# A change to a kernel

A Trainium2 kernel in raw Bass. Each change is traced through the code before it is run; then its result is given, and at the end why.

## The inputs

From the reference program:

~~~python
D_MODEL = 1024
BATCH = 1
SEQ = 1024
DEPTH = 1
DEC_BATCH = 8
DEC_SEQ = 4
PAST_LEN = 8192
PAGE_SIZE = 128
D_A = D_MODEL // 2
H_A = 4
DK = D_A // H_A
DV = D_A // H_A
D_B = D_MODEL - D_A
POOL_WINDOWS = (2, 4, 8, 16)
POOL_GROUP = D_B // len(POOL_WINDOWS)
POOL_HIST = max(POOL_WINDOWS) - 1
D_MIX = D_A + D_B
D_IN = 4 * D_A + D_B
CHUNK = 64
N_EXPERTS = 32
TOP_K = 4
D_FF = 1024
SWIGLU_LIMIT = 7.0
SWIGLU_ALPHA = 1.702
EPS = 1e-6
kernel_name = "hymba_hgrn2_pool_moe_adaln_step"
_drawn_inputs = setup_inputs
def setup_inputs(seed: int = 0) -> dict:
    key = jax.random.key(seed)
    ks = jax.random.split(key, 24)
    f32 = jnp.float32
    nrm = lambda k, shp, s: jax.random.normal(k, shp, f32) * s
    return {
        "x_prompt": nrm(ks[0], (BATCH, SEQ, D_MODEL), 1.0),
        "x_sample": nrm(ks[1], (DEC_BATCH, DEC_SEQ, D_MODEL), 1.0),
        "state_hgrn": nrm(ks[2], (DEPTH, DEC_BATCH, H_A, DK, DV), 0.5),
        "state_pool": nrm(ks[3], (DEPTH, DEC_BATCH, POOL_HIST, D_B), 1.0),
        "c_prompt": nrm(ks[4], (BATCH, D_MODEL), 1.0),
        "c_sample": nrm(ks[5], (DEC_BATCH, D_MODEL), 1.0),
        "w_ada": nrm(ks[6], (DEPTH, D_MODEL, 6 * D_MODEL), 0.5 * D_MODEL ** -0.5),
        "b_ada": nrm(ks[7], (DEPTH, 6 * D_MODEL), 0.02),
        "norm1": 1.0 + nrm(ks[8], (DEPTH, D_MODEL), 0.02),
        "norm2": 1.0 + nrm(ks[9], (DEPTH, D_MODEL), 0.02),
        "w_in": nrm(ks[10], (DEPTH, D_MODEL, D_IN), D_MODEL ** -0.5),
        "lower_bounds": nrm(ks[11], (DEPTH + 1, D_A), 0.5),
        "hgrn_norm": 1.0 + nrm(ks[12], (DEPTH, H_A, DV), 0.02),
        "w_pool": nrm(ks[13], (DEPTH, len(POOL_WINDOWS), POOL_GROUP, POOL_GROUP), POOL_GROUP ** -0.5),
        "pool_scale": 1.0 + nrm(ks[14], (DEPTH, D_B), 0.1),
        "w_out": nrm(ks[15], (DEPTH, D_MIX, D_MODEL), D_MIX ** -0.5),
        "w_router": nrm(ks[16], (DEPTH, D_MODEL, N_EXPERTS), D_MODEL ** -0.5),
        "b_router": nrm(ks[17], (DEPTH, N_EXPERTS), 0.01),
        "w_gu": nrm(ks[18], (DEPTH, N_EXPERTS, D_MODEL, 2 * D_FF), D_MODEL ** -0.5),
        "b_gu": nrm(ks[19], (DEPTH, N_EXPERTS, 2 * D_FF), 0.02),
        "w_down": nrm(ks[20], (DEPTH, N_EXPERTS, D_FF, D_MODEL), D_FF ** -0.5),
        "b_down": nrm(ks[21], (DEPTH, N_EXPERTS, D_MODEL), 0.02),
        "final_norm": 1.0 + nrm(ks[22], (D_MODEL,), 0.02),
    }
def setup_inputs(seed=0):
    import zlib
    import numpy as np
    out = dict(_drawn_inputs(seed))
    spreads = {}
    factors = {'norm1': 3.156,
     'norm2': 3.0,
     'hgrn_norm': 5.531,
     'b_router': 20.056,
     'b_gu': 8.0,
     'b_down': 42.403,
     'final_norm': 7.897}
    for name, (base, spread) in spreads.items():
        noise = np.random.default_rng([zlib.crc32(name.encode()), seed]).standard_normal(out[name].shape)
        drawn = base * np.exp(spread * noise) if base else spread * noise
        out[name] = __import__('jax').numpy.asarray(drawn.astype(out[name].dtype))
    for name, factor in factors.items():
        out[name] = (out[name] * factor).astype(out[name].dtype)
    return out
~~~

## The kernel

This version passes the check below. Parts that the changes do not touch are left out, as marked.

~~~python
from contextlib import ExitStack
import concourse.bass as bass
from concourse import mybir
F32 = mybir.dt.float32
F32R = mybir.dt.float32r
I32 = mybir.dt.int32
U32 = mybir.dt.uint32
ALU = mybir.AluOpType
ACT = mybir.ActivationFunctionType
AX = mybir.AxisListType.X
P = 128
D = 1024
KT = D // P
# ... lines 14 to 18 left out
NTOK = 1024
NB, TS = 8, 4
NS = NB * TS
TILES = NTOK // P
NT = NTOK + NS
NC = 1 + NB
MODS = 6
SH1, SC1, G1, SH2, SC2, G2 = range(MODS)
E = 32
TOPK = 4
FF = 1024
FT = FF // P
LIMIT = 7.0
# ... lines 32 to 42 stand in the diff
    def __init__(self, nc, phase):
        super().__init__()
        self.nc, self.phase = nc, phase
    def __missing__(self, name):
        self[name] = self.nc.alloc_semaphore(f"{self.phase}_{name}")
        return self[name]
    def clear(self):
        self.nc.clear_and_free_semaphores(list(self.values()))
# ... lines 51 to 53 left out
def modulation(nc, a, scratch):
    NP = MODS * D // 512
    BUF = 3
    s = Signals(nc, "ada")
    with ExitStack() as ctx:
        def sb(name, shape, dt=F32):
            return ctx.enter_context(nc.sbuf_tensor(name, shape, dt))
# ... lines 61 to 63 left out
        c9 = sb("c9", [NC, D])
        sig = sb("sig", [NC, D])
        ident = sb("identa", [P, P])
        cT = sb("cT", [P, KT * NC])
        blank = sb("blank", [P, SLOTS // P, 2], I32)
# ... lines 69 to 73 left out
        def _(sp):
            sp.dma_start(c9[0:1, :], a["c_prompt"]).then_inc(s["c_in"], 16)
            sp.dma_start(c9[1:NC, :], a["c_sample"]).then_inc(s["c_in"], 16)
            with sp.Fori(0, NP // BUF) as i:
                for j in range(BUF):
                    sp.wait_ge(s[f"w_free{j}"], i + 1)
                    sp.wait_ge(s[f"mod_free{j}"], i + 1)
                    cols = bass.ds((i * BUF + j) * 512, 512)
# ... lines 82 to 84 left out
        def _(pool):
# ... lines 86 to 90 left out
            pool.iota(blank[:, :, 1], [[1, SLOTS // P]], base=NT * TOPK, channel_multiplier=SLOTS // P).then_inc(s["blank"], 1)
            pool.wait_ge(s["blank"], 1)
            pool.dma_start(scratch["slots"].rearrange("(p n) c -> p n c", p=P), blank[:, :, :]).then_inc(s["list_out"], 16)
            pool.wait_ge(s["list_out"], 16)
        @block.tensor
        def _(pe):
            for j in range(BUF):
                pe.sem_inc(s[f"w_free{j}"], 1)
# ... lines 99 to 113 left out
        def _(act):
            act.wait_ge(s["c_in"], 32)
            act.activation(sig[:, :], c9[:, :], ACT.Sigmoid).then_inc(s["c_sig"], 1)
            with act.Fori(0, NP // BUF) as i:
                for j in range(BUF):
                    act.wait_ge(s[f"mod{j}"], i + 1)
                    act.dma_start(scratch["mod"][:, bass.ds((i * BUF + j) * 512, 512)], modt[j][:, :]).then_inc(s[f"mod_out{j}"], 16)
# ... lines 121 to 123 left out
        def _(dve):
            for j in range(BUF):
                dve.sem_inc(s[f"mod_free{j}"], 1)
                dve.sem_inc(s[f"mod_out{j}"], 16)
            dve.wait_ge(s["c_sig"], 1)
            dve.tensor_tensor(sig[:, :], sig[:, :], c9[:, :], ALU.mult).then_inc(s["c_silu"], 1)
            dve.wait_ge(s["cT_ps"], 1)
            dve.tensor_copy(cT[:, :], pt[:, 0:KT * NC]).then_inc(s["cT"], 1)
            with dve.Fori(0, NP // BUF) as i:
                for j in range(BUF):
# ... lines 134 to 136 left out
                    dve.tensor_tensor(modt[j][:, :], pm[j][0:NC, :], bada[j][:, :], ALU.add).then_inc(s[f"mod{j}"], 1)
                    dve.engine_nop().then_inc(s[f"mod_free{j}"], 1)
    s.clear()
def mixing(nc, a, scratch, out, keep):
    s = Signals(nc, "mix")
    with ExitStack() as ctx:
        def sb(name, shape, dt=F32):
            return ctx.enter_context(nc.sbuf_tensor(name, shape, dt))
# ... lines 145 to 201 left out
        ic = sb("ic", [P, 16])
# ... lines 203 to 225 left out
        def _(sp):
            sp.dma_start(small[0:2 * H, :], a["lower_bounds"].rearrange("r (h p) -> (r h) p", p=P)).then_inc(s["small_in"], 16)
            sp.dma_start(small[2 * H:3 * H, :], a["pool_scale"].rearrange("o (h p) -> (o h) p", p=P)).then_inc(s["small_in"], 16)
            sp.dma_start(x[:, :], a["norm1"].broadcast_to([P, D])).then_inc(s["rows_in"], 16)
            sp.dma_start(h[:, :], a["norm2"].broadcast_to([P, D])).then_inc(s["rows_in"], 16)
            for dst, m in adds:
                sp.dma_start(dst[:, :], mod[0:1, m * D:(m + 1) * D].broadcast_to([P, D])).then_inc(s["rows_in"], 16)
# ... lines 233 to 243 left out
            def store(t):
                sp.wait_ge(s["x1"], t + 1)
                sp.dma_start(scratch["x1"][bass.ds(t * P, P), :], x[:, :]).then_inc(s["x1_out"], 16)
                sp.wait_ge(s["h2"], 2 * t + 2)
                sp.dma_start(scratch["h2"][bass.ds(t * P, P), :], h[:, :]).then_inc(s["h2_out"], 16)
                sp.wait_ge(s["x1_out"], t * 16 + 16)
                sp.sem_inc(s["met"], 1)
            with sp.Fori(0, TILES - 1) as t:
                store(t)
                sp.dma_start(x[:, :], a["x_prompt"][0, bass.ds(t * P + P, P), :]).then_inc(s["x_in"], 16)
# ... lines 254 to 258 left out
            sp.dma_start(x[0:NS, :], a["norm1"].broadcast_to([NS, D])).then_inc(s["rows_s"], 16)
            sp.dma_start(h[0:NS, :], a["norm2"].broadcast_to([NS, D])).then_inc(s["rows_s"], 16)
            for dst, m in adds:
                for j in range(NB):
                    sp.dma_start(dst[j * TS:(j + 1) * TS, :], mod[1 + j:2 + j, m * D:(m + 1) * D].broadcast_to([TS, D])).then_inc(s["rows_s"], 16)
# ... lines 264 to 270 left out
            sp.dma_start(scratch["x1"][NTOK:NT, :], x[0:NS, :]).then_inc(s["x1_out"], 16)
            sp.wait_ge(s["h2"], 2 * TILES + 2)
            sp.dma_start(scratch["h2"][NTOK:NT, :], h[0:NS, :]).then_inc(s["h2_out"], 16)
# ... lines 274 to 276 left out
            sp.dma_start(scratch["table"], tab_f[:, :]).then_inc(s["tab_out"], 16)
# ... lines 278 to 286 left out
        def pe_tile(pe, t, T, G, blocks, sample):
# ... lines 288 to 294 left out
            for half, bank in enumerate((pA, pB)):
                pe.wait_ge(s["h1"], 2 * t + half + 1)
                for c in range(4):
                    kt = half * 4 + c
# ... lines 299 to 302 left out
            for bank, first, name in ((pF, HW, "f_mm"), (pQ, 0, "q_mm"), (pV, 4 * HW, "v_mm")):
                pe.wait_ge(s[f"w_in{first // HW}"], 16)
# ... lines 305 to 313 left out
            for bank, first, name in ((pI, 2 * HW, "i_mm"), (pG, 3 * HW, "g_mm")):
                pe.wait_ge(s[f"w_in{first // HW}"], 16)
# ... lines 316 to 401 left out
            for half, bank in enumerate((pA, pB)):
                pe.wait_ge(s["h2"], 2 * t + half + 1)
                for c in range(4):
                    kt = half * 4 + c
# ... lines 406 to 435 left out
        def act_route(act, t, T):
            done = t + 1
            act.wait_ge(s["nmax"], done)
            act.activation(sm[0:T, 1:5], top[0:T, 0:TOPK], ACT.Exp, bias=sm[0:T, 0:1], accum_out=sm[0:T, 5:6]).then_inc(s["etop"], 1)
        def act_tile(act, t, T, G, blocks, sample):
# ... lines 441 to 449 left out
            def gates():
                act.wait_ge(s["g_mm"], done)
                act.activation(gs[0:T, :], pG[0:T, :], ACT.Sigmoid).then_inc(s["sgg"], 1)
# ... lines 453 to 455 left out
            act.activation(hT[:, 0:4 * T], pA[:, 0:4 * T], ACT.Copy).then_inc(s["hT_lo"], 1)
# ... lines 457 to 459 left out
            act.activation(sgf[:, 0:n], pF[:, 0:n], ACT.Sigmoid).then_inc(s["sgf"], 1)
            act.wait_ge(s["q_mm"], done)
            act.activation(sgq[:, 0:n], pQ[:, 0:n], ACT.Sigmoid).then_inc(s["sgq"], 1)
# ... lines 463 to 465 left out
            if not sample:
                act.wait_ge(s["carried"], done)
                act.activation(vx[:, :, HIST:HIST + T], pV[:, 0:n].rearrange("p (h t) -> p h t", h=H), ACT.Copy).then_inc(s["vx"], 1)
            act.wait_ge(s["i_mm"], done)
            act.activation(v[0:T, :], pI[0:T, :], ACT.Copy).then_inc(s["v"], 1)
            if sample:
                gates()
                act.activation(vtc, pV[:, 0:n], ACT.Copy).then_inc(s["vtc"], 1)
                act.activation(vxs[:, :, :, HIST:HIST + TS], pV[:, 0:n].rearrange("p (h b t) -> p h b t", h=H, b=NB), ACT.Copy)
                act.wait_ge(s["hist_ps"], 1)
                act.activation(vxs[:, :, :, 0:HIST], pB[:, 0:H * NB * HIST].rearrange("p (h b t) -> p h b t", h=H, b=NB), ACT.Copy).then_inc(s["vx"], 1)
                act.wait_ge(s["vrow_s_ps"], 1)
                act.activation(junk[0:NS, 0:HW], pA[0:NS, :], ACT.Copy).then_inc(s["vrow_s"], 1)
# ... lines 479 to 489 left out
            act.activation(kT[0:T, :], pW[0:T, :], ACT.Copy).then_inc(s["kT"], 1)
# ... lines 491 to 498 left out
            act.activation(rs[0:T, 2:2 + H], ss[0:T, 2:2 + H], ACT.Sqrt, scale=1.0 / P, bias=eps[0:T, :]).then_inc(s["rooto"], 1)
            act.wait_ge(s["oT_ps"], done)
            act.activation(mixT[:, 0:n], pA[:, 0:n], ACT.Copy).then_inc(s["oT"], 1)
# ... lines 502 to 504 left out
            act.activation(hT[:, 0:4 * T], pA[:, 0:4 * T], ACT.Copy).then_inc(s["h2T_lo"], 1)
        @block.scalar
        def _(act):
            act.wait_ge(s["lbd"], 1)
            act.activation(lb[:, :], lbd[:, :], ACT.Sigmoid).then_inc(s["lb"], 1)
# ... lines 510 to 514 left out
            act.activation(junk[:, 0:HW], pB[:, :], ACT.Copy).then_inc(s["vrow"], 1)
# ... lines 516 to 526 left out
        def dve_route(dve, t, T):
            done = t + 1
            dve.wait_ge(s["router_mm"], done)
            dve.tensor_tensor(lg[0:T, :], pI[0:T, 0:E], b_rt[0:T, :], ALU.add).then_inc(s["lg"], 1)
            dve.wait_ge(s["lg"], done)
            dve.sem_inc(s["met"], 1)
# ... lines 533 to 551 left out
            dve.tensor_reduce(chosen[0:T, :], hot[0:T, :].rearrange("p (c e) -> p e c", c=TOPK), AX, ALU.add).then_inc(s["chosen"], 1)
            pd = pdense[0:T, bass.ds(t, 1), :] if not isinstance(t, int) else pdense[0:T, t:t + 1, :]
            dve.tensor_reduce(pos[0:T, :], hotp[0:T, :].rearrange("p (c e) -> p e c", c=TOPK), AX, ALU.add).then_inc(s["pd"], 1)
# ... lines 555 to 558 left out
            dve.tensor_tensor(pos[0:T, :], pB[0:T, 0:E], slot0[0:T, :], ALU.add).then_inc(s["pos"], 1)
            dve.wait_ge(s["pos"], done)
            dve.tensor_tensor(hot[0:T, :].rearrange("p (c e) -> p c e", c=TOPK), hot[0:T, :].rearrange("p (c e) -> p c e", c=TOPK),
                              pos[0:T, :].unsqueeze(1).broadcast_to([T, TOPK, E]), ALU.mult).then_inc(s["hotpos"], 1)
            dve.tensor_tensor(slot0[:, :], slot0[:, :], pB[:, E:2 * E], ALU.add).then_inc(s["rank_used"], 1)
            dve.wait_ge(s["hotpos"], done)
            dve.tensor_reduce(slotf[0:T, :], hot[0:T, :].rearrange("p (c e) -> p c e", c=TOPK), AX, ALU.add).then_inc(s["slotf"], 1)
# ... lines 566 to 570 left out
        def dve_tile(dve, t, T, G, blocks, sample):
# ... lines 572 to 580 left out
            for half in range(2):
# ... lines 582 to 584 left out
                dve.tensor_tensor(h[0:T, cut], h[0:T, cut], add1[0:T, cut], ALU.add).then_inc(s["h1"], 1)
# ... lines 586 to 597 left out
            dve.tensor_tensor_scan(b[:, 0:n], rmask[:, 0:n], lf[:, 0:n], 0.0, ALU.mult, ALU.add).then_inc(s["b"], 1)
            dve.wait_ge(s["b"], done)
            bg = b[:, 0:n].rearrange("p (g c) -> p g c", c=G)
            dve.tensor_tensor(dk[:, 0:n].rearrange("p (g c) -> p g c", c=G), bg[:, :, G - 1:G].broadcast_to([P, n // G, G]), bg, ALU.subtract).then_inc(s["dk"], 1)
# ... lines 602 to 604 left out
            def take(i):
# ... lines 606 to 608 left out
                dve.sem_inc(s["met"], 1)
# ... lines 610 to 613 left out
            for i, B in enumerate(blocks):
# ... lines 615 to 619 left out
                dve.tensor_tensor(dr, right, border.broadcast_to(list(left.shape)), ALU.subtract).then_inc(s["dlev"], 1)
# ... lines 621 to 644 left out
            if sample:
                for j in range(NB):
                    dve.wait_ge(s["S_s_mm"], j + 1)
                    bank = (pG, pF)[j % 2]
                    for m in range(H):
                        c = m * NS + j * TS + TS - 1
                        dve.scalar_tensor_tensor(out=S0[:, j, m, :], in0=S0[:, j, m, :], scalar=eb[:, c:c + 1],
                                                 in1=bank[:, m * P:(m + 1) * P], op0=ALU.mult, op1=ALU.add).then_inc(s["S_s"], 1)
# ... lines 653 to 661 left out
            for half in range(2):
# ... lines 663 to 665 left out
                dve.tensor_tensor(h[0:T, cut], h[0:T, cut], add2[0:T, cut], ALU.add).then_inc(s["h2"], 1)
# ... lines 667 to 669 left out
        def _(dve):
            dve.sem_inc(s["h2_out"], 16)
            dve.sem_inc(s["slotc_free"], 1)
# ... lines 673 to 680 left out
            dve.tensor_tensor(lbd[:, :], cols[:, 0:H], cols[:, H:2 * H], ALU.subtract).then_inc(s["lbd"], 1)
# ... lines 682 to 684 left out
            dve.scalar_tensor_tensor(out=mul1[:, :], in0=mul1[:, :], scalar=1.0, in1=x[:, :], op0=ALU.add, op1=ALU.mult)
            dve.scalar_tensor_tensor(out=mul2[:, :], in0=mul2[:, :], scalar=1.0, in1=h[:, :], op0=ALU.add, op1=ALU.mult).then_inc(s["x_free"], 1)
# ... lines 687 to 689 left out
            with dve.Fori(1, TILES) as t:
                dve_tile(dve, t, P, P, BLOCKS, False)
            dve.wait_ge(s["rows_s"], 16 * (2 + 5 * NB))
            dve.scalar_tensor_tensor(out=mul1[0:NS, :], in0=mul1[0:NS, :], scalar=1.0, in1=x[0:NS, :], op0=ALU.add, op1=ALU.mult)
            dve.scalar_tensor_tensor(out=mul2[0:NS, :], in0=mul2[0:NS, :], scalar=1.0, in1=h[0:NS, :], op0=ALU.add, op1=ALU.mult).then_inc(s["rows_s_set"], 1)
# ... lines 695 to 698 left out
            M = ITEMS + 1
# ... lines 700 to 702 left out
            dve.tensor_tensor(cnt[:, :], slot0[:, :], region0[:, :], ALU.subtract).then_inc(s["im0"], 1)
            dve.wait_ge(s["im0"], 1)
            dve.tensor_scalar(im["m"][:, :], cnt[:, :], 0.0, None, ALU.is_gt).then_inc(s["im0"], 1)
            step = 2
            for c in range(1, -(-(NT - TAIL) // ITEM)):
                dve.tensor_scalar(im["t"][:, :], cnt[:, :], float(c * ITEM + TAIL), None, ALU.is_gt).then_inc(s["im0"], 1)
                step += 1
                dve.wait_ge(s["im0"], step)
                dve.tensor_tensor(im["m"][:, :], im["m"][:, :], im["t"][:, :], ALU.add).then_inc(s["im0"], 1)
                step += 1
                dve.wait_ge(s["im0"], step)
            dve.tensor_tensor_scan(im["cum"][:, :], ones[:, 0:E], im["m"][:, :], 0.0, ALU.mult, ALU.add).then_inc(s["im1"], 1)
            dve.wait_ge(s["im1"], 1)
            dve.tensor_scalar(im["le"][0:M, :], im["cum"][0:M, :], iota_p[0:M, 0:1], None, ALU.is_le).then_inc(s["im1"], 1)
            dve.wait_ge(s["im1"], 2)
            dve.tensor_reduce(ic[0:M, 0:1], im["le"][0:M, :], AX, ALU.add)
            dve.tensor_tensor(im["lem"][0:M, :], im["le"][0:M, :], im["m"][0:M, :], ALU.mult).then_inc(s["im1"], 1)
            dve.wait_ge(s["im1"], 3)
            dve.tensor_reduce(ic[0:M, 1:2], im["lem"][0:M, :], AX, ALU.add)
            dve.tensor_scalar(im["hot"][0:M, :], iota_e[0:M, :], ic[0:M, 0:1], None, ALU.is_equal).then_inc(s["im1"], 1)
            dve.wait_ge(s["im1"], 4)
            dve.tensor_tensor(ic[0:M, 2:3], iota_p[0:M, 0:1], ic[0:M, 1:2], ALU.subtract)
            dve.tensor_tensor(im["hot"][0:M, :], im["hot"][0:M, :], cnt[0:M, :], ALU.mult).then_inc(s["im1"], 1)
            dve.wait_ge(s["im1"], 5)
            dve.tensor_reduce(ic[0:M, 3:4], im["hot"][0:M, :], AX, ALU.add)
            dve.tensor_scalar(ic[0:M, 4:5], ic[0:M, 2:3], float(ITEM), None, ALU.mult).then_inc(s["im1"], 1)
            dve.wait_ge(s["im1"], 6)
# ... lines 730 to 737 stand in the diff
        def pool_route(pool, t, T):
            done = t + 1
            pool.wait_ge(s["slotc"], done)
            pool.sem_inc(s["met"], 1)
            for c in range(TOPK):
                pool.indirect_dma_start(scratch["slots"][:, :], bass.IndirectOffsetOnAxis(ap=slotc[0:T, c:c + 1], axis=0),
                                        entry[0:T, c, :], None).then_inc(s["listed"], 16)
        def pool_listed(pool, t):
            pool.wait_ge(s["listed"], 64 * t + 64)
            pool.sem_inc(s["slotc_free"], 1)
        def pool_tile(pool, t, T, G, blocks, sample):
# ... lines 749 to 753 left out
            pool.sem_inc(s["met"], 1)
            pool.tensor_scalar(k[:, 0:n], f[:, 0:n], -1.0, 1.0, ALU.mult, ALU.add).then_inc(s["k"], 1)
# ... lines 756 to 776 left out
            for g, w in enumerate(WINDOWS):
# ... lines 778 to 783 left out
                pool.tensor_tensor(dst, c[:, :, :, sh:width], c[:, :, :, 0:nw], ALU.add).then_inc(s["win"], 1)
# ... lines 785 to 790 left out
            pool.tensor_tensor(pw1[:, 0:n].rearrange("p (h b t) -> p h b t", h=H, b=nb), wd[:, 0:n].rearrange("p (h b t) -> p h b t", h=H, b=nb),
                               src[:, :, :, HIST:HIST + tt], ALU.subtract).then_inc(s["pool_d"], 1)
            if not sample:
                pool.wait_ge(s["pool_d"], done)
                pool.sem_inc(s["met"], 1)
# ... lines 796 to 817 left out
        def _(pool):
# ... lines 819 to 853 left out
            pool.iota(entries[:, :, :, 0], [[P, TILES + 1], [0, TOPK]], base=0, channel_multiplier=1)
            pool.iota(entries[:, :, :, 1], [[P * TOPK, TILES + 1], [1, TOPK]], base=0, channel_multiplier=TOPK)
# ... lines 856 to 863 left out
            pool.tensor_scalar(slot0[:, :], iota_e[:, :], float(REGION), 0.0, ALU.mult, ALU.add)
            pool.tensor_scalar(region0[:, :], iota_e[:, :], float(REGION), 0.0, ALU.mult, ALU.add)
            for g, w in enumerate(WINDOWS):
                last = pool.tensor_scalar(icnt[:, g, :], wd[:, 0:P], float(w), 1.0, ALU.min, ALU.mult)
# ... lines 868 to 870 left out
            pool.sem_inc(s["carried"], 1)
# ... lines 872 to 874 left out
            prompt_tile(0)
            with pool.Fori(1, TILES) as t:
                prompt_tile(t)
            pool_tile(pool, TILES, NS, TS, BLOCKS_S, True)
            pool_route(pool, TILES, NS)
            pool.wait_ge(s["listed"], 64 * (TILES + 1))
    s.clear()
def experts(nc, a, scratch):
# ... lines 883 to 889 stand in the diff
            return ctx.enter_context(nc.sbuf_tensor(name, shape, dt))
        def ps(name):
            return ctx.enter_context(nc.psum_tensor(name, [P, 512], F32))
        raw = [sb(f"raw{c}", [P, 2, 1024]) for c in range(KT + DN)]
        hi = [sb(f"hi{j}", [P, 2, 512], F32R) for j in range(RING)]
        lo = [sb(f"lo{j}", [P, 2, 512], F32R) for j in range(RING)]
        table = sb("table", [1, (ITEMS + 1) * 3], I32)
        identm = sb("identm", [P, P])
        bgu = sb("bgu", [2 * E, 2 * FF], F32R)
        eye = sb("eye", [2 * E, E])
# ... lines 900 to 905 stand in the diff
        act1 = sb("actm", [P, FF])
        aT = sb("aT", [P, FT, P])
        y = sb("y", [P, D])
        pg = [[ps(f"pg{u}{b}") for b in range(2)] for u in range(2)]
        py = [ps("py0"), ps("py1")]
        pt = [ps("pt0"), ps("pt1")]
        block = ctx.enter_context(nc.Block())
        gu_view = a["w_gu"][0].rearrange("e (k p) n -> e k p n", p=P)
        dn_view = a["w_down"][0].rearrange("e (k p) n -> e p k n", p=P)
        def field(eng, i, c, top):
            return eng.value_load(table[0:1, bass.ds(i * 3 + c, 1)], min_val=0, max_val=top)
        def each_item(eng, body):
            with eng.Fori(0, ITEMS) as i:
# ... lines 919 to 924 stand in the diff
        @block.sync
        def _(sp):
            sp.dma_start(table[:, :], scratch["table"].rearrange("i c -> (i c)").unsqueeze(0)).then_inc(s["table"], 16)
            for half in range(2):
                sp.dma_start(raw[KT + DN - 1][half * E:(half + 1) * E, :, :].rearrange("e u n -> e (u n)"), a["b_gu"][0]).then_inc(s["b_in"], 16)
            sp.wait_ge(s["table"], 16)
            def load(e, c):
                if c < KT:
                    dst, src = raw[c][:, :, :].rearrange("p u n -> p (u n)"), gu_view[bass.ds(e, 1), c].rearrange("o p n -> (o p) n")
                else:
                    dst, src = raw[c][:, :, :], dn_view[bass.ds(e, 1), :, 2 * (c - KT):2 * (c - KT) + 2, :].rearrange("o p k n -> (o p) k n")
                sp.dma_start(dst, src).then_inc(s[f"raw{c}"], 16)
            e0 = field(sp, 0, 1, E - 1)
            for c in range(KT + DN):
                if c == KT + DN - 1:
                    sp.wait_ge(s["bgu"], 1)
                load(e0, c)
            def reload(i, e_next, c):
                if c < KT:
                    sp.wait_ge(s["gu_done"], i * GRAINS + FREED[c])
# ... lines 945 to 949 left out
            def item(i):
                e_next = field(sp, i + 1, 1, E - 1)
                for c in range(RING // 2):
                    reload(i, e_next, c)
                with sp.If(field(sp, i + 1, 0, IDLE) < IDLE):
                    for c in range(RING // 2, KT + DN):
                        reload(i, e_next, c)
            each_item(sp, item)
        @block.gpsimd
        def _(pool):
            pool.memset(identm[:, :], 0.0).then_inc(s["ident0"], 1)
            pool.wait_ge(s["ident0"], 1)
            pool.affine_select(out=identm[:, :], in_=identm[:, :], compare_op=ALU.not_equal, fill=1.0,
# ... lines 963 to 997 stand in the diff
                if half == 0:
                    pe.wait_ge(s["xg"], item * 16 + 16)
                else:
                    pe.wait_ge(s["xlo"], item * 2 + 1)
                for c in range(4):
                    last = pe.transpose(pt[1][:, c * P:(c + 1) * P], xg[:, (half * 4 + c) * P:(half * 4 + c + 1) * P], identm[:, :])
                last.then_inc(s["x_ps"], 1)
            def transpose_act(i, b):
                pe.wait_ge(s["act"], i * 2 + b + 1)
                for c in range(4):
                    last = pe.transpose(pt[0][:, c * P:(c + 1) * P], act1[:, (b * 4 + c) * P:(b * 4 + c + 1) * P], identm[:, :])
                last.then_inc(s["aT_ps"], 1)
# ... lines 1010 to 1026 stand in the diff
                    for u in range(2):
# ... lines 1028 to 1033 stand in the diff
                pe.wait_ge(s["y1"], i + 1)
                for kt in range(KT - 2):
                    if kt % 2 == 0:
                        pe.wait_ge(s[f"raw{KT + kt // 2}"], i * 16 + 16)
                    if kt == 2:
                        transpose_act(i, 1)
                    if kt == 3:
# ... lines 1041 to 1051 stand in the diff
                    last.then_inc(s[f"y_mm{n}"], 1)
            pe.wait_ge(s["ident"], 1)
            pe.wait_ge(s["table"], 16)
# ... lines 1055 to 1061 stand in the diff
                kt, b = ORDER[q % GRAINS]
                act.wait_ge(s[f"raw{kt}"], (i + q // GRAINS) * 16 + 16)
                if q >= RING:
                    act.wait_ge(s["gu_done"], i * GRAINS + q - RING + 1)
                act.activation(hi[q % RING][:, :, :], grain(q), ACT.Copy).then_inc(s["hi"], 1)
            def rows_hi(item, half):
                act.wait_ge(s["x_ps"], item * 2 + half + 1)
                act.activation(xs[:, half * 4:half * 4 + 4, 0, :], pt[1][:, :].rearrange("p (k t) -> p k t", k=4), ACT.Copy).then_inc(s["xhi"], 1)
            def squash(i, b):
                act.wait_ge(s["gate"], i * 2 + b + 1)
                act.activation(sig[:, :], gate[:, :], ACT.Sigmoid, scale=ALPHA).then_inc(s["sig"], 1)
# ... lines 1073 to 1085 stand in the diff
                act_cols(i, 1)
# ... lines 1087 to 1096 stand in the diff
            for half in range(2):
# ... lines 1098 to 1104 stand in the diff
                dve.wait_ge(s["hi"], i * GRAINS + q + 1)
                dve.tensor_tensor(lo[q % RING][:, :, :], grain(q), hi[q % RING][:, :, :].bitcast(F32), ALU.subtract).then_inc(s["lo"], 1)
            def rows_lo(item, half):
                dve.wait_ge(s["xhi"], item * 2 + half + 1)
                dve.tensor_tensor(xs[:, half * 4:half * 4 + 4, 1, :], pt[1][:, :].rearrange("p (k t) -> p k t", k=4),
                                  xs[:, half * 4:half * 4 + 4, 0, :].bitcast(F32), ALU.subtract).then_inc(s["xlo"], 1)
            def swiglu(i, b):
# ... lines 1112 to 1117 stand in the diff
                dve.tensor_tensor(gate[:, :], gate[:, :], sig[:, :], ALU.mult).then_inc(s["glu"], 1)
                dve.wait_ge(s["glu"], i * 2 + b + 1)
# ... lines 1120 to 1131 stand in the diff
                swiglu(i, 1)
                rows_lo(i + 1, 0)
                split_lo(i, GRAINS + 2)
                split_lo(i, GRAINS + 3)
                rows_lo(i + 1, 1)
                for q in range(4, RING):
# ... lines 1138 to 1144 stand in the diff
            dve.wait_ge(s["ident"], 1)
            for half in range(2):
                dve.tensor_copy(eye[half * E:(half + 1) * E, :], identm[half * E:(half + 1) * E, half * E:(half + 1) * E])
            dve.engine_nop().then_inc(s["eye"], 1)
            dve.wait_ge(s["eye"], 1)
            dve.wait_ge(s["bgu_hi"], 1)
            dve.tensor_tensor(bgu[E:2 * E, :], raw[KT + DN - 1][E:2 * E, :, :].rearrange("e u n -> e (u n)"), bgu[E:2 * E, :].bitcast(F32), ALU.subtract).then_inc(s["bgu"], 1)
            dve.wait_ge(s["table"], 16)
            select(0)
            for half in range(2):
# ... lines 1155 to 1161 stand in the diff
        def sb(name, shape, dt=F32):
            return ctx.enter_context(nc.sbuf_tensor(name, shape, dt))
        def two(name, shape, dt=F32):
            return [sb(f"{name}{j}", shape, dt) for j in range(2)]
        s = Signals(nc, "cmb")
        probs, pdense, ident = keep["probs"], keep["pdense"], keep["ident"]
        gate2, gate2_s, fnorm = sb("gate2", [P, D]), sb("gate2_s", [NS, D]), sb("fnorm", [P, D])
        bdown = sb("bdown", [E, D])
        eps = sb("epsc", [P, 1])
        pr, pd, pT = two("pr", [P, TOPK]), two("pd", [P, E]), two("pT", [E, P])
        yk = two("yk", [P, TOPK, D])
        x1, acc, res, sq = two("x1c", [P, D]), two("acc", [P, D]), two("res", [P, D]), sb("sq", [P, D])
# ... lines 1174 to 1178 left out
        def all_tiles(eng, body, T_last=NS):
            with eng.Fori(0, PAIRS) as i:
                for u in range(2):
                    body(i, u, P, i * 2 + u, False)
            body(PAIRS, 0, T_last, TILES, True)
        def all_tiles_lagged(eng, first, second):
            def each(part, i, u, sample=False):
                part(i, u, NS if sample else P, TILES if sample else i * 2 + u, sample)
            each(first, 0, 0)
            with eng.Fori(0, PAIRS - 1) as i:
                each(first, i, 1)
                each(second, i, 0)
                each(first, i + 1, 0)
                each(second, i, 1)
            each(first, PAIRS - 1, 1)
            each(second, PAIRS - 1, 0)
            each(first, PAIRS, 0, True)
            each(second, PAIRS - 1, 1)
            each(second, PAIRS, 0, True)
        def pick(ap, t, T):
            return ap[0:T, t:t + 1, :] if isinstance(t, int) else ap[0:T, bass.ds(t, 1), :]
        @block.sync
        def _(sp):
            sp.dma_start(gate2[:, :], scratch["mod"][0:1, G2 * D:].broadcast_to([P, D])).then_inc(s["rows"], 16)
            for j in range(NB):
                sp.dma_start(gate2_s[j * TS:(j + 1) * TS, :], scratch["mod"][1 + j:2 + j, G2 * D:].broadcast_to([TS, D])).then_inc(s["rows"], 16)
            sp.dma_start(fnorm[:, :], a["final_norm"].unsqueeze(0).broadcast_to([P, D])).then_inc(s["rows"], 16)
            sp.dma_start(bdown[:, :], a["b_down"][0]).then_inc(s["rows"], 16)
            def tile(i, u, T, t, sample):
                sp.wait_ge(s[f"sum{u}"], i + 1)
                rows = scratch["y"].rearrange("(t c) d -> t (c d)", c=TOPK)
                sp.dma_start(yk[u][0:T, :, :].rearrange("p c d -> p (c d)"), rows[NTOK:NT, :] if sample else rows[bass.ds(t * P, P), :]).then_inc(s[f"yk{u}"], 16)
# ... lines 1211 to 1214 left out
        def _(pool):
            for u in range(2):
                pool.sem_inc(s[f"sum{u}"], 1)
            def tile(i, u, T, t, sample):
# ... lines 1219 to 1224 left out
                pool.tensor_tensor(acc[u][0:T, :], acc[u][0:T, :], x1[u][0:T, :], ALU.add).then_inc(s[f"sum{u}"], 1)
# ... lines 1226 to 1238 left out
        def _(act):
            for u in range(2):
                act.sem_inc(s[f"out{u}"], 16)
            def tile(i, u, T, t, sample):
                act.wait_ge(s[f"pT_ps{u}"], i + 1)
                act.activation(pT[u][:, 0:T], ppT[u][0:E, 0:T], ACT.Copy).then_inc(s[f"pT{u}"], 1)
            def norm(i, u, T, t, sample):
# ... lines 1246 to 1249 left out
                act.activation(r[u][0:T, :], ss[u][0:T, :], ACT.Sqrt, scale=1.0 / D, bias=eps[0:T, :]).then_inc(s[f"root{u}"], 1)
# ... lines 1251 to 1257 left out
        def _(dve):
            dve.memset(eps[:, :], EPS).then_inc(s["epsc"], 1)
            dve.wait_ge(s["rows"], 16 * (NB + 3))
            def tile(i, u, T, t, sample):
# ... lines 1262 to 1270 left out
                for c in range(1, TOPK):
                    dve.wait_ge(s[f"part{u}"], i * (TOPK - 1) + c)
                    last = dve.scalar_tensor_tensor(out=acc[u][0:T, :], in0=yk[u][0:T, c, :], scalar=pr[u][0:T, c:c + 1],
                                                    in1=acc[u][0:T, :], op0=ALU.mult, op1=ALU.add)
                    last.then_inc(s[f"part{u}" if c < TOPK - 1 else f"weighed{u}"], 1)
# ... lines 1276 to 1283 left out
def build(nc, a, out):
    def dram(name, shape, dt=F32):
        return nc.dram_tensor(name, shape, dt, kind="Internal").ap()
    scratch = {
# ... lines 1288 to 1321 left out
~~~

## The check

Each version is built for the chip and then run in the instruction-level simulator with its race detector on. The run must end, and the outputs must be finite and agree with the reference within bounds. A version can fail by a data race, a semaphore race, a deadlock, NaN or inf, wrong values, a read of memory that it has not written, or a refusal by the build. The simulator fills memory that was never written with NaN and refuses most reads of bytes that still belong to an earlier tile.

## Change 1, to the kernel above

~~~diff
--- before.py
+++ after.py
@@ -32,11 +32,11 @@
 ALPHA = 1.702
 EPS = 1e-6
 ITEM = P
-TAIL = 0
+TAIL = 32
 REGION = -(-NT // ITEM) * ITEM
 SLOTS = E * REGION
 ITEMS = E + NT * TOPK // ITEM
-IDLE = 1
+IDLE = 2
 BLOCKS = (1, 2, 4, 8, 16, 32, 64)
 BLOCKS_S = (1, 2)
 class Signals(dict):
@@ -730,8 +730,14 @@
             dve.tensor_tensor(ic[0:M, 5:6], ic[0:M, 3:4], ic[0:M, 4:5], ALU.subtract).then_inc(s["im1"], 1)
             dve.wait_ge(s["im1"], 7)
             dve.scalar_tensor_tensor(out=ic[0:M, 6:7], in0=ic[0:M, 0:1], scalar=float(REGION), in1=ic[0:M, 4:5], op0=ALU.mult, op1=ALU.add)
-            dve.tensor_scalar(ic[0:M, 7:8], ic[0:M, 0:1], float(E), float(IDLE), ALU.is_equal, ALU.mult).then_inc(s["im1"], 1)
+            dve.tensor_scalar(ic[0:M, 7:8], ic[0:M, 0:1], float(E), float(IDLE), ALU.is_equal, ALU.mult)
+            dve.tensor_scalar(ic[0:M, 8:9], ic[0:M, 5:6], float(ITEM), None, ALU.is_gt)
+            dve.tensor_scalar(ic[0:M, 9:10], ic[0:M, 5:6], float(ITEM + TAIL), None, ALU.is_gt).then_inc(s["im1"], 1)
             dve.wait_ge(s["im1"], 8)
+            dve.tensor_tensor(ic[0:M, 8:9], ic[0:M, 8:9], ic[0:M, 9:10], ALU.subtract).then_inc(s["im1"], 1)
+            dve.wait_ge(s["im1"], 9)
+            dve.tensor_tensor(ic[0:M, 7:8], ic[0:M, 7:8], ic[0:M, 8:9], ALU.add).then_inc(s["im1"], 1)
+            dve.wait_ge(s["im1"], 10)
             dve.tensor_copy(tab_f[:, 0:1], ic[0:M, 7:8])
             dve.tensor_scalar(tab_f[:, 1:2], ic[0:M, 0:1], float(E - 1), None, ALU.min)
             dve.tensor_scalar(tab_f[:, 2:3], ic[0:M, 6:7], float(SLOTS - ITEM - TAIL), None, ALU.min).then_inc(s["items"], 1)
@@ -883,7 +889,9 @@
     s = Signals(nc, "moe")
     GRAINS, RING = 2 * KT, 8
     ORDER = [(kt, b) for kt in range(4) for b in range(2)] + [(kt, b) for b in range(2) for kt in range(4, KT)]
-    FREED = [ORDER.index((kt, 1)) + 1 for kt in range(KT)]
+    FREED = [2 * kt + 3 if kt < 4 else ORDER.index((kt, 1)) + 1 for kt in range(KT)]
+    TAILED = {2: (0,), 4: (1,), 6: (2,), 8: (3, 4), 9: (5,), 10: (6,), 11: (7,)}
+    W = FF // 4
     DN = KT // 2
     with ExitStack() as ctx:
         def sb(name, shape, dt=F32):
@@ -900,6 +908,12 @@
         sel = sb("sel", [2 * E, P], F32R)
         idx = sb("idx", [P, 2], I32)
         dest = sb("dest", [P, 2], I32)
+        idx_t = sb("idx_t", [TAIL, 2], I32)
+        dest_t = sb("dest_t", [TAIL, 2], I32)
+        xg_t = sb("xg_t", [TAIL, D])
+        xs_t = sb("xs_t", [P, KT, TAIL])
+        act_t = sb("act_t", [P, W])
+        aT_t = xs_t[:, :, :].rearrange("p (c k) t -> p c (k t)", c=2)
         xg = sb("xg", [P, D])
         xs = sb("xs", [P, KT, 2, P], F32R)
         gate, sig, up = (sb(n, [P, 512]) for n in ("gatem", "sigm", "upm"))
@@ -919,6 +933,14 @@
                 cls = field(eng, i, 0, IDLE)
                 with eng.If(cls < IDLE):
                     body(i)
+        def per_class(eng, body):
+            with eng.Fori(0, ITEMS) as i:
+                cls = field(eng, i, 0, IDLE)
+                with eng.If(cls < IDLE):
+                    with eng.If(cls < 1):
+                        body(i, False)
+                    with eng.Else():
+                        body(i, True)
         def grain(q):
             kt, b = ORDER[q % GRAINS]
             return raw[kt][:, :, b * 512:(b + 1) * 512]
@@ -963,35 +985,47 @@
                                base=0, pattern=[[-1, P]], channel_multiplier=1).then_inc(s["ident"], 1)
             pool.wait_ge(s["table"], 16)
             def load_slots(item):
-                first = field(pool, item, 2, SLOTS - ITEM)
+                first = field(pool, item, 2, SLOTS - ITEM - TAIL)
                 pool.dma_start(idx[:, :], scratch["slots"][bass.ds(first, P), :]).then_inc(s["idx"], 16)
+                pool.dma_start(idx_t[:, :], scratch["slots"][bass.ds(first + P, TAIL), :]).then_inc(s["idx"], 16)
             def gather(item):
-                pool.wait_ge(s["idx"], item * 16 + 16)
+                pool.wait_ge(s["idx"], item * 32 + 32)
                 pool.sem_inc(s["met"], 1)
                 pool.indirect_dma_start(xg[:, :], None, scratch["h2"][:, :],
                                         bass.IndirectOffsetOnAxis(ap=idx[:, 0:1], axis=0)).then_inc(s["xg"], 16)
+                pool.indirect_dma_start(xg_t[:, :], None, scratch["h2"][:, :],
+                                        bass.IndirectOffsetOnAxis(ap=idx_t[:, 0:1], axis=0)).then_inc(s["xg_t"], 16)
             load_slots(0)
             gather(0)
-            pool.dma_start(dest[:, :], scratch["slots"][0:P, :]).then_inc(s["y_out"], 16)
-            def item(i):
-                pool.wait_ge(s["y_out"], i * 16 + 16)
+            pool.dma_start(dest[:, :], scratch["slots"][0:P, :]).then_inc(s["y_out"], 32)
+            def item(i, tail):
+                pool.wait_ge(s["y_out"], i * 32 + 32)
                 pool.wait_ge(s["xg"], i * 16 + 16)
+                pool.wait_ge(s["xg_t"], i * 16 + 16)
                 pool.sem_inc(s["met"], 1)
-                pool.tensor_copy(dest[:, :], idx[:, :]).then_inc(s["dest"], 1)
+                pool.tensor_copy(dest[:, :], idx[:, :])
+                pool.tensor_copy(dest_t[:, :], idx_t[:, :]).then_inc(s["dest"], 1)
                 pool.wait_ge(s["dest"], i + 1)
                 load_slots(i + 1)
                 pool.wait_ge(s["x_ps"], i * 2 + 2)
+                pool.wait_ge(s["xt_ps"], i + 1)
                 gather(i + 1)
+                if tail:
+                    pool.wait_ge(s["y_t"], i + 2)
+                    pool.sem_inc(s["met"], 1)
+                    pool.indirect_dma_start(scratch["y"][:, :], bass.IndirectOffsetOnAxis(ap=dest_t[:, 1:2], axis=0),
+                                            act1[0:TAIL, :], None, bounds_check=NT * TOPK - 1, oob_is_err=False).then_inc(s["y_out"], 16)
                 pool.wait_ge(s["y0"], i + 2)
                 pool.wait_ge(s["y1"], i + 2)
                 pool.sem_inc(s["met"], 1)
                 pool.indirect_dma_start(scratch["y"][:, :], bass.IndirectOffsetOnAxis(ap=dest[:, 1:2], axis=0),
-                                        y[:, :], None, bounds_check=NT * TOPK - 1, oob_is_err=False).then_inc(s["y_out"], 16)
+                                        y[:, :], None, bounds_check=NT * TOPK - 1, oob_is_err=False).then_inc(s["y_out"], 16 if tail else 32)
                 with pool.If(field(pool, i + 1, 0, IDLE) == IDLE):
-                    pool.wait_ge(s["y_out"], i * 16 + 32)
+                    pool.wait_ge(s["y_out"], i * 32 + 64)
                     pool.wait_ge(s["xg"], i * 16 + 32)
+                    pool.wait_ge(s["xg_t"], i * 16 + 32)
                     pool.sem_inc(s["met"], 1)
-            each_item(pool, item)
+            per_class(pool, item)
         @block.tensor
         def _(pe):
             def transpose_rows(item, half):
@@ -1010,17 +1044,59 @@
             def down(i, kt, n):
                 return pe.matmul(py[n][:, :], aT[:, kt, :], raw[KT + kt // 2][:, kt % 2, n * 512:(n + 1) * 512],
                                  start=(kt == 0), stop=(kt == KT - 1))
-            def item(i):
+            def tail_rows(i):
+                pe.wait_ge(s["xg_t"], i * 16 + 16)
+                for kt in range(KT):
+                    last = pe.transpose(py[1][:, kt * TAIL:(kt + 1) * TAIL], xg_t[:, kt * P:(kt + 1) * P], identm[0:TAIL, 0:TAIL])
+                last.then_inc(s["xt_ps"], 1)
+            def tail_bias():
+                for g in range(4):
+                    pe.matmul(py[0][g * TAIL:(g + 1) * TAIL, :], sel[:, 0:TAIL].bitcast(F32),
+                              bgu[:, :].rearrange("e (u n) -> e u n", u=2)[:, :, g * W:(g + 1) * W].bitcast(F32), start=True, stop=False)
+            def tail_up(kt):
+                for g in range(4):
+                    last = pe.matmul(py[0][g * TAIL:(g + 1) * TAIL, :], xs_t[:, kt, :], raw[kt][:, :, g * W:(g + 1) * W],
+                                     start=False, stop=(kt == KT - 1))
+                return last
+            def tail_act(i):
+                pe.wait_ge(s["act_t"], i + 1)
+                for c in range(2):
+                    last = pe.transpose(pg[0][0][:, c * P:(c + 1) * P], act_t[:, c * P:(c + 1) * P], identm[:, :])
+                last.then_inc(s["aTt_ps"], 1)
+            def tail_down(kt):
+                g, c = kt // 2, kt % 2
+                for n in range(4):
+                    last = pe.matmul(pg[1][0][n * TAIL:(n + 1) * TAIL, 0:W], aT_t[:, c, g * TAIL:(g + 1) * TAIL],
+                                     raw[KT + g][:, c, n * W:(n + 1) * W], start=(kt == 0), stop=(kt == KT - 1))
+                return last
+            def item(i, tail):
+                if tail:
+                    pe.wait_ge(s["y1"], i + 1)
+                    tail_rows(i)
+                else:
+                    for name in ("xt_ps", "gt_mm", "aTt_ps", "yt_mm"):
+                        pe.sem_inc(s[name], 1)
                 for q, (kt, b) in enumerate(ORDER):
                     if kt == 0:
                         if b == 0:
                             pe.wait_ge(s["sel"], i + 1)
                             pe.wait_ge(s["xlo"], i * 2 + 2)
                         pe.wait_ge(s["up"], i * 2 + 1 + b)
+                        if b == 0:
+                            pe.wait_ge(s["y_t"], i + 1)
                         for u in range(2):
                             pe.matmul(pg[u][b][:, :], sel[:, :], bgu[:, u * FF + b * 512:u * FF + (b + 1) * 512], start=True, stop=False)
                     pe.wait_ge(s["lo"], i * GRAINS + q + 1)
                     wh, wl = hi[q % RING], lo[q % RING]
+                    if tail and q == 2:
+                        pe.wait_ge(s["xt"], i + 1)
+                        pe.wait_ge(s["y0"], i + 1)
+                        tail_bias()
+                    if tail:
+                        for k in TAILED.get(q, ()):
+                            last = tail_up(k)
+                        if q == GRAINS - 5:
+                            last.then_inc(s["gt_mm"], 1)
                     for u in range(2):
                         pe.matmul(pg[u][b][:, :], xs[:, kt, 0, :], wh[:, u, :], start=False, stop=False)
                         pe.matmul(pg[u][b][:, :], xs[:, kt, 0, :], wl[:, u, :], start=False, stop=False)
@@ -1028,6 +1104,8 @@
                         last = pe.matmul(pg[u][b][:, :], xs[:, kt, 1, :], wh[:, u, :], start=False, stop=(kt == KT - 1))
                     last.then_inc(s["gu_done"], 1)
                 transpose_act(i, 0)
+                if tail:
+                    tail_act(i)
                 transpose_rows(i + 1, 0)
                 pe.wait_ge(s["aT"], i * 2 + 1)
                 pe.wait_ge(s["y0"], i + 1)
@@ -1041,11 +1119,18 @@
                         transpose_rows(i + 1, 1)
                     if kt == 4:
                         pe.wait_ge(s["aT"], i * 2 + 2)
+                    if tail:
+                        if kt == 0:
+                            pe.wait_ge(s["aT_t"], i + 1)
+                        tail_down(kt)
                     for n in range(2):
                         last = down(i, kt, n)
                     if kt % 2:
                         last.then_inc(s["dn_done"], 1)
                 pe.wait_ge(s[f"raw{KT + DN - 1}"], i * 16 + 16)
+                if tail:
+                    tail_down(KT - 2)
+                    tail_down(KT - 1).then_inc(s["yt_mm"], 1)
                 for n in range(2):
                     for kt in (KT - 2, KT - 1):
                         last = down(i, kt, n)
@@ -1055,7 +1140,7 @@
             for half in range(2):
                 transpose_rows(0, half)
             pe.wait_ge(s["bgu"], 1)
-            each_item(pe, item)
+            per_class(pe, item)
         @block.scalar
         def _(act):
             def split_hi(i, q):
@@ -1073,13 +1158,25 @@
             def act_cols(i, b):
                 act.wait_ge(s["aT_ps"], i * 2 + b + 1)
                 act.activation(aT[:, b * 4:b * 4 + 4, :], pt[0][:, :].rearrange("p (k t) -> p k t", k=4), ACT.Copy).then_inc(s["aT"], 1)
-            def item(i):
+            def item(i, tail):
+                if tail:
+                    act.wait_ge(s["xt_ps"], i + 1)
+                    act.activation(xs_t[:, :, :], py[1][:, 0:KT * TAIL].rearrange("p (k t) -> p k t", k=KT), ACT.Copy).then_inc(s["xt"], 1)
+                else:
+                    for name in ("xt", "sig_t", "aT_t", "y_t"):
+                        act.sem_inc(s[name], 1)
                 for q in range(RING, GRAINS):
                     split_hi(i, q)
+                if tail:
+                    act.wait_ge(s["gate_t"], i + 1)
+                    act.activation(sig[:, 0:W], gate[:, 0:W], ACT.Sigmoid, scale=ALPHA).then_inc(s["sig_t"], 1)
                 squash(i, 0)
                 for q in range(3):
                     split_hi(i, GRAINS + q)
                 act_cols(i, 0)
+                if tail:
+                    act.wait_ge(s["aTt_ps"], i + 1)
+                    act.activation(aT_t, pg[0][0][:, 0:2 * P].rearrange("p (c t) -> p c t", c=2), ACT.Copy).then_inc(s["aT_t"], 1)
                 squash(i, 1)
                 rows_hi(i + 1, 0)
                 split_hi(i, GRAINS + 3)
@@ -1087,10 +1184,16 @@
                 rows_hi(i + 1, 1)
                 for q in range(4, RING):
                     split_hi(i, GRAINS + q)
+                if tail:
+                    act.wait_ge(s["yt_mm"], i + 1)
+                    for n in range(4):
+                        last = act.activation(act1[0:TAIL, n * W:(n + 1) * W], pg[1][0][n * TAIL:(n + 1) * TAIL, 0:W], ACT.Copy)
+                    last.then_inc(s["y_t"], 1)
                 act.wait_ge(s["y_mm0"], i + 1)
-                act.wait_ge(s["y_out"], i * 16 + 16)
+                act.wait_ge(s["y_out"], i * 32 + 32)
                 act.activation(y[:, 0:512], py[0][:, :], ACT.Copy).then_inc(s["y0"], 1)
             act.sem_inc(s["y0"], 1)
+            act.sem_inc(s["y_t"], 1)
             act.wait_ge(s["b_in"], 32)
             act.activation(bgu[:, :], raw[KT + DN - 1][0:2 * E, :, :].rearrange("e u n -> e (u n)"), ACT.Copy).then_inc(s["bgu_hi"], 1)
             act.wait_ge(s["table"], 16)
@@ -1098,7 +1201,7 @@
                 rows_hi(0, half)
             for q in range(RING):
                 split_hi(0, q)
-            each_item(act, item)
+            per_class(act, item)
         @block.vector
         def _(dve):
             def split_lo(i, q):
@@ -1112,6 +1215,9 @@
                 dve.wait_ge(s["gu_done"], i * GRAINS + (GRAINS - 4 if b == 0 else GRAINS))
                 if b:
                     dve.wait_ge(s["act"], i * 2 + 1)
+                else:
+                    dve.wait_ge(s["act_t"], i + 1)
+                    dve.wait_ge(s["y_out"], i * 32 + 32)
                 dve.tensor_scalar(gate[:, :], pg[0][b][:, :], LIMIT, None, ALU.min).then_inc(s["gate"], 1)
                 dve.tensor_scalar(up[:, :], pg[1][b][:, :], -LIMIT, LIMIT, ALU.max, ALU.min).then_inc(s["up"], 1)
                 dve.wait_ge(s["sig"], i * 2 + b + 1)
@@ -1120,12 +1226,27 @@
                 dve.wait_ge(s["up"], i * 2 + b + 3)
                 dve.scalar_tensor_tensor(out=act1[:, b * 512:(b + 1) * 512], in0=up[:, :], scalar=1.0, in1=gate[:, :],
                                          op0=ALU.add, op1=ALU.mult).then_inc(s["act"], 1)
+            def swiglu_tail(i):
+                dve.wait_ge(s["gt_mm"], i + 1)
+                dve.tensor_scalar(gate[:, 0:W], py[0][:, 0:W], LIMIT, None, ALU.min).then_inc(s["gate_t"], 1)
+                dve.tensor_scalar(up[:, 0:W], py[0][:, W:2 * W], -LIMIT, LIMIT, ALU.max, ALU.min).then_inc(s["up_t"], 1)
+                dve.wait_ge(s["sig_t"], i + 1)
+                dve.tensor_tensor(gate[:, 0:W], gate[:, 0:W], sig[:, 0:W], ALU.mult).then_inc(s["glu_t"], 1)
+                dve.wait_ge(s["glu_t"], i + 1)
+                dve.wait_ge(s["up_t"], i + 1)
+                dve.scalar_tensor_tensor(out=act_t[:, :], in0=up[:, 0:W], scalar=1.0, in1=gate[:, 0:W],
+                                         op0=ALU.add, op1=ALU.mult).then_inc(s["act_t"], 1)
             def select(item):
                 e = field(dve, item, 1, E - 1)
                 dve.tensor_copy(sel[:, :].unsqueeze(1), eye[:, bass.ds(e, 1)].unsqueeze(2).broadcast_to([2 * E, 1, P])).then_inc(s["sel"], 1)
-            def item(i):
+            def item(i, tail):
                 for q in range(RING, GRAINS):
                     split_lo(i, q)
+                if tail:
+                    swiglu_tail(i)
+                else:
+                    for name in ("gate_t", "up_t", "glu_t", "act_t"):
+                        dve.sem_inc(s[name], 1)
                 swiglu(i, 0)
                 for q in range(2):
                     split_lo(i, GRAINS + q)
@@ -1138,7 +1259,7 @@
                     split_lo(i, GRAINS + q)
                 select(i + 1)
                 dve.wait_ge(s["y_mm1"], i + 1)
-                dve.wait_ge(s["y_out"], i * 16 + 16)
+                dve.wait_ge(s["y_out"], i * 32 + 32)
                 dve.tensor_copy(y[:, 512:1024], py[1][:, :]).then_inc(s["y1"], 1)
             dve.sem_inc(s["y1"], 1)
             dve.sem_inc(s["up"], 2)
@@ -1155,7 +1276,7 @@
                 rows_lo(0, half)
             for q in range(RING):
                 split_lo(0, q)
-            each_item(dve, item)
+            per_class(dve, item)
     s.clear()
 def combination(nc, a, scratch, out, keep):
     with ExitStack() as ctx:
~~~

### Trace

1. The diff in order.
- Constants: `TAIL` 0→32, `IDLE` 1→2.
- Routing table: columns 8 and 9 of `ic`, two more `im1` steps, a three-valued class.
- `experts`: new `FREED`, `TAILED`, `W`=256; buffers `idx_t, dest_t, xg_t, xs_t, act_t`, alias `aT_t`; `per_class` with If/Else.
- Pool: second slot load and gather; `y_out` and `idx` count 32 per item; a second scatter from `act1[0:TAIL]`.
- PE: `tail_*` on `py[0]`, `py[1]`, `pg[0][0]`, `pg[1][0]`; otherwise `sem_inc` on `xt_ps, gt_mm, aTt_ps, yt_mm`.
- ACT: tail copies; otherwise `sem_inc` on `xt, sig_t, aT_t, y_t`.
- DVE: `swiglu_tail`; otherwise `sem_inc` on `gate_t, up_t, glu_t, act_t`.

2. Does the table give the right classes? NT=1056, REGION=1152, ITEMS=65. The item count is (cnt>0) plus (cnt > 128c+32) for c=1..7. For cnt=140 there is one item with `ic5`=140: (140>128)−(140>160)=1, class 1. For cnt=200 there are two items: remainders 200 (class 1−1=0) and 72 (class 0). An idle row has an all-zero `hot`, so `ic5`≤0 and class 2. The largest real start is 31·1152+7·128=36608, below the clip 36864−160=36704. `ic` has 16 columns, and waits 8, 9, 10 match the increments. Unsignalled neighbours precede the signalled one on a strict FIFO engine. Values close.

3. Space in `experts`, bytes per partition: raw 98304, hi 32768, lo 32768, table 792, identm 512, bgu 8192, eye 128, sel 512, four index tiles 32, `xg_t` 4096, `xs_t` 1024, `act_t` 1024, xg 4096, xs 8192, gate/sig/up 6144, act1, aT, y 12288. The sum is 210872. The shown `keep` tensors (`probs`, `pdense`, `ident`) have left-out allocations; if 144+1152+512, the total is 212680, against about 212,800. It fits by about 150 bytes on what is visible; alignment and any other kept tensor are unseen.

4. Are weights still present for the tail? ORDER puts kt0..3 at q=0..7, then kt4..7 with b=0 at q=8..11. `tail_up(0)` runs at q=2, 1 at q=4, 2 at q=6, 3 and 4 at q=8, 5 at 9, 6 at 10, 7 at 11; each follows a `lo` wait covering that kt. SP reloads kt0..3 at `gu_done` 3, 5, 7, 9, the increments after those matmuls. q=11=GRAINS−5 raises `gt_mm`. Closed by in-order matmul completion.

5. PSUM. `tail_bias` starts `py[0]` in four quadrants after `y0`≥i+1, and later calls use `start=False`. M=32 at partitions 0, 32, 64, 96 is legal. The transposes into `py[1]` wait on `y1`; ACT copies them, and PE waits on `xt` before going on, so the later `down` is clear of that read. `tail_act` overwrites `pg[0][0]` after `transpose_act` waited on `act`, hence after DVE's gate read. `tail_down` fills `pg[1][0]`; feature g·256+c·128+p meets `raw[KT+g][:, c]`, the right row. The next bias matmul waits `y_t`≥i+1.

6. Aliases. `aT_t` lies over `xs_t`; ACT writes it after `aTt_ps`, behind every `tail_up`. `act1[0:TAIL]` is rewritten after `yt_mm`, behind both activation transposes; DVE's next write waits `y_out`≥i·32+32. `gate` and `sig` reuse is fenced by `act_t` and `sig_t`.

7. Counts on Pool. The initial DMA gives `y_out` 32; trip 0 waits 32, a tail adds 16+16, a plain item adds 32, and trip 1 waits 64. `idx` waits item·32+32 for two loads. `idx_t` is copied to `dest_t` before reload; `dest`'s increment sits on the second copy, and each core runs its share in order. Padding entries have destinations from NT·TOPK up, dropped by `bounds_check`. These close.

8. Deadlock? In a tail, ACT waits `xt_ps` (PE, at the item's start), then `gate_t` (DVE, after `gt_mm` at q=11). PE waits `xt`, then `act_t`, then `aT_t`. Each is produced by an earlier stage. No cycle on printed lines.

9. Are plain-branch increments ordered with tail increments on the same semaphore? `sem_inc` carries no engine work. The Trainium skill's PSUM page says the sequencer waits only for dispatch of earlier engine instructions, not completion, so such an increment can fire with a matmul in flight. Taking item i as tail and i+1 as plain, each semaphore needs checking. `xt_ps`: PE later waits `xt`, which needs it. `gt_mm`: closed by PE's `act_t` wait. `aTt_ps`: closed by `aT_t`. On DVE, `swiglu` waits `act_t`. On ACT, `xt`, `sig_t` and `aT_t` are closed by later waits that depend on their consumers.

10. `yt_mm` and `y_t` remain. PE issues `tail_down(KT - 1).then_inc(s["yt_mm"], 1)`, four `down` matmuls, then item i+1's class test and `pe.sem_inc(s[name], 1)`. No printed PE wait in between depends on `yt_mm`. With `yt_mm`=i, ACT's `act.wait_ge(s["yt_mm"], i + 1)` can be met by that sequencer increment while the tail matmul is in flight.

11. `y_t` starts at 1 and is i+1 before item i's copies. ACT issues four copies, the last with `.then_inc(s["y_t"], 1)`, waits `y_mm0` and an old `y_out`, copies `y`, and then item i+1's plain branch does `act.sem_inc`. `y_mm0` comes from PE and says nothing about those copies. The early increment makes `y_t`=i+2, releasing Pool's `pool.wait_ge(s["y_t"], i + 2)` and its scatter of `act1`, also PE's `y_t`≥i+2 before overwriting `pg[1][0]`. Whether the loop or If drains the engine is not printed. Elsewhere this kernel uses `dve.engine_nop().then_inc` to follow engine work, and its printed `sem_inc` calls seed counters or follow waits.

12. Would it be met? The mean load is 4224/32=132 slots per expert, so classes 0 and 1 should alternate; a tail followed by a plain item is expected.

13. Weighing: arithmetic, banks, aliases and counts close; space is tight but fits as visible. The leading fault is the two increments in steps 10 and 11, where one wait can be met either by a finished engine instruction or by the next item's sequencer increment. A data race on `act1` or `pg[1][0]` follows from it. The forecast is a semaphore race, with real doubt about whether the detector treats same-engine increments as ordered.

Verdict before the run: it fails with a semaphore race (chance of passing: 46 in 100).

### Result

The version failed with a semaphore race.

~~~text
SemaphoreRace: PE (I-2993) increments semaphore 134:moe_yt_mm from 2 to 3 and is not ordered after Activation (I-3808)'s wait for it >= 2, which can be met by PE (I-3504) (incremented it to 2) and also by this update: on hardware the wait may pass after either.
~~~

## Trying a fix

Step 10 found it: PE (I-3504) is item 1's last `tail_down`, PE (I-2993) item 2's plain `sem_inc`, Activation (I-3808) the `yt_mm` wait. PE needs ACT's `y_t` first; step 11's `y_t` increment gets ACT's own wait, since Pool's scatter of `act1` and PE's overwriting of `pg[1][0]` rest on that count.

~~~diff
--- before.py
+++ after.py
@@ -1075,4 +1075,5 @@
                     tail_rows(i)
                 else:
+                    pe.wait_ge(s["y_t"], i + 1)
                     for name in ("xt_ps", "gt_mm", "aTt_ps", "yt_mm"):
                         pe.sem_inc(s[name], 1)
@@ -1164,4 +1165,5 @@
                     act.activation(xs_t[:, :, :], py[1][:, 0:KT * TAIL].rearrange("p (k t) -> p k t", k=KT), ACT.Copy).then_inc(s["xt"], 1)
                 else:
+                    act.wait_ge(s["y_t"], i + 1)
                     for name in ("xt", "sig_t", "aT_t", "y_t"):
                         act.sem_inc(s[name], 1)
~~~

With seed 1, `y_t` is i+1 once item i−1 is through, so both waits are reachable. PE's increment then follows ACT's `yt_mm` wait, and ACT's increment follows its own copies. PE already waits for this count at q=0, and ACT reaches it without item i of PE, so no cycle appears. The other branch counters have ordering waits on printed lines. A second fault hidden by the early stop remains the main risk. Chance of passing: 83 in 100.

The patched version passed the check.

The run confirms that both waits are met and that the patched version ends clean; it was not run on a chip. The patch cures the fault. Only `yt_mm` and `y_t` needed the waits; the other six counters that PE and ACT raise in the plain branch now stand behind them, so their earlier raising is given up. ACT also holds its next `split_hi` until its own copies land. Neither hunk was run alone, so no run shows the need for the ACT one: it rests on step 11, for Pool's scatter of `act1` and PE's overwriting of `pg[1][0]`. The order of PE's `yt_mm` increment does not need it, because ACT issues both `y_t` increments that could meet PE's new wait after its own `yt_mm` wait.

## Why change 1 failed

An increment that a wait did not count is safe when it is ordered after that wait, or after the increments that the wait counted. The message applies this rule. Before the change neither `yt_mm` nor `y_t` existed, and `each_item` ran one path with no bare increment to keep counts level. On a chip ACT could copy `pg[1][0]` early, while the tail's matmul is in flight; harm is possible but was not run.

The trace in hindsight. The forecast of a semaphore race was right, at a chance of passing close to even. Steps 10 and 11 decided it, and step 10 names the reported semaphore and wait. Step 9's closure of the DVE counters holds: in a tail item `swiglu`'s wait on `act_t` can be met by nothing but `swiglu_tail`'s last increment, and the waits on `sig_t`, `glu_t` and `up_t` close the others before the next item's `dve.sem_inc`. Step 11's second fault was never reported: the failing run names `yt_mm` alone, and the patched version mends both at once. Step 3 rested on left-out `keep` allocations; the build did not refuse the version. Step 13's doubt is settled: the checker does not take a sequencer increment as ordered after an earlier matmul's increment on the same engine unless a wait or an explicit drain in between covers that matmul. The data race that step 13 says follows was not reported.

To carry over. When a branch replaces engine-completed increments with a bare `sem_inc` to keep counts level, check for each semaphore that the bare increment is ordered after the earlier waits that it could meet, or after the increments that those waits counted.
